# A change to a kernel

A Trainium2 kernel in raw Bass. Each change is traced through the code before it is run; then its result is given, and at the end why.

## The inputs

From the reference program:

~~~python
D_MODEL = 1024
BATCH = 1
SEQ = 256
DEPTH = 2
DEC_BATCH = 8
DEC_SEQ = 1
PAST_LEN = 1024
PAGE_SIZE = 128
HEAD_DIM = 64
MOBA_HEADS = 8
NSA_HEADS = 8
NSA_KV_HEADS = 2
NSA_GROUP = NSA_HEADS // NSA_KV_HEADS
ATTN_HEADS = MOBA_HEADS + NSA_HEADS
MOBA_BLOCK = 256
MOBA_TOPK = 3
CMP_BLOCK = 32
CMP_HIDDEN = 2 * HEAD_DIM
SEL_BLOCK = 64
SEL_TOPK = 16
WINDOW = 512
WIN_QBLOCK = 128
Q_CHUNK = 16
NUM_BUCKETS = 32
MAX_DISTANCE = 128
S5_GROUP_CH = 16
S5_GROUPS = D_MODEL // S5_GROUP_CH
S5_STATE = 64
DT_MIN = 0.001
DT_MAX = 0.1
D_FF = 4 * D_MODEL
N_ATTN_LAYERS = (DEPTH + 1) // 2
N_SSM_LAYERS = DEPTH // 2
MOBA_W = MOBA_HEADS * HEAD_DIM
NSA_Q_W = NSA_HEADS * HEAD_DIM
NSA_KV_W = NSA_KV_HEADS * HEAD_DIM
IN_COLS = 3 * MOBA_W + NSA_Q_W + 6 * NSA_KV_W + 3 * NSA_HEADS
SCALE = HEAD_DIM ** -0.5
EPS = 1e-6
kernel_name = "moba_nsa_s5_hybrid_step"
~~~

The reference program's inputs, by name, type and shape:

~~~text
x_prompt: float32 [1, 256, 1024]
x_sample: float32 [8, 1, 1024]
cache_moba_kv: float32 [1, 80, 128, 2, 8, 64]
cache_nsa_kv: float32 [1, 80, 128, 4, 2, 64]
state_nsa_win: float32 [1, 8, 512, 2, 2, 64]
state_s5: float32 [1, 8, 2, 64, 64]
page_table: int32 [8, 8]
c_prompt: float32 [1, 1024]
c_sample: float32 [8, 1024]
rel_bias: float32 [32, 16]
attn_norm_g: float32 [1, 1024]
attn_ada_w: float32 [1, 1024, 3072]
attn_ada_b: float32 [1, 3072]
attn_w_in: float32 [1, 1024, 2840]
attn_qk_g: float32 [1, 6, 64]
nsa_cmp_pos: float32 [1, 2, 32, 64]
nsa_cmp_w1: float32 [1, 2, 2048, 128]
nsa_cmp_w2: float32 [1, 2, 128, 64]
attn_w_out: float32 [1, 1024, 1024]
ssm_norm_g: float32 [1, 1024]
ssm_ada_w: float32 [1, 1024, 3072]
ssm_ada_b: float32 [1, 3072]
s5_a_re: float32 [1, 64, 64]
s5_a_im: float32 [1, 64, 64]
s5_log_dt: float32 [1, 64]
s5_b_re: float32 [1, 64, 64, 16]
s5_b_im: float32 [1, 64, 64, 16]
s5_c_re: float32 [1, 64, 16, 64]
s5_c_im: float32 [1, 64, 16, 64]
s5_d: float32 [1, 1024]
s5_w_glu: float32 [1, 1024, 2048]
mlp_norm_g: float32 [2, 1024]
mlp_ada_w: float32 [2, 1024, 3072]
mlp_ada_b: float32 [2, 3072]
mlp_w1: float32 [2, 1024, 4096]
mlp_w2: float32 [2, 4096, 1024]
~~~

## The kernel

This version passes the check below. Parts that the changes do not touch are left out, as marked.

~~~python
from contextlib import ExitStack
import concourse.bass as bass
from concourse import mybir
F32 = mybir.dt.float32
I32 = mybir.dt.int32
ALU = mybir.AluOpType
ACT = mybir.ActivationFunctionType
AX = mybir.AxisListType.X
DS = bass.DynSlice
P = 128
D = 1024
KC = D // P
TP, TS = 256, 8
T = TP + TS
PAST, PAGE = 1024, 128
PAGES = PAST // PAGE
# ... lines 17 to 20 left out
MQ, MK, MV, NQ, KCMP, VCMP, KSEL, VSEL, KWIN, VWIN, GATE = 0, 512, 1024, 1536, 2048, 2176, 2304, 2432, 2560, 2688, 2816
# ... lines 22 to 33 left out
C_ID, C_MB, C_G, C_DM, C_AM, C_NI, C_MC, C_OM, C_GT, C_JM, C_SL, C_ALL = 0, 128, 130, 138, 146, 150, 154, 162, 226, 290, 294, 303
TWO_PI_A, TWO_PI_B, TWO_PI_C = 6.28125, 0.0019350051879882812, 3.019916050561733e-07
ROUND = 12582912.0
def at(ap, *dims):
    return bass.AP(tensor=ap.tensor, offset=ap.offset, ap=[list(ap.ap[0])] + [list(d) for d in dims])
# ... lines 39 to 44 stand in the diff
def panel_full(seq):
    return 16 * (seq // SLOTS + 1)
def mlp_full(n):
# ... lines 48 to 50 left out
KVS = 8
KV_CMP, KV_MK, KV_MV, KV_SK, KV_WK, KV_SV, KV_WV, KV_END = 0, 32, 96, 160, 176, 184, 200, 208
def kv_full_value(seq):
    total = 0
    for n in range(seq % KVS, seq + 1, KVS):
        total += 32 if n < KV_MK else 64 if KV_SK <= n < KV_WK or KV_SV <= n < KV_WV else 16
    return total
class Signals:
    def __init__(self, sem):
# ... lines 60 to 67 left out
        self.small_tr = sem("small_tr")
# ... lines 69 to 82 left out
        self.mods_ready = sem("mods_ready")
# ... lines 84 to 115 left out
        self.p_ready = sem("p_ready")
        self.l_done = sem("l_done")
        self.pv_done = sem("pv_done")
        self.osum_ready = sem("osum_ready")
# ... lines 120 to 124 left out
        self.cp_ready = sem("cp_ready")
# ... lines 126 to 139 left out
        self.dve_step = sem("dve_step")
# ... lines 141 to 175 left out
        self.win_log = sem("win_log")
        self.bias_nsa = sem("bias_nsa")
# ... lines 178 to 187 left out
def program(nc, I, O):
    scratch = nc.dram_tensor("toeplitz_rows", [16, 384], F32).ap()
    with ExitStack() as ctx:
# ... lines 191 to 198 left out
        ones = sb("ones", [P, P])
        cst = sb("cst", [P, C_ALL])
# ... lines 201 to 208 left out
        def take(n, rows=P):
            a = arena[0:rows, used[0]:used[0] + n]
            used[0] += n
            return a
        z = take(2 * IN_COLS).rearrange("p (t c) -> p t c", t=2)
        zs = take(IN_COLS, TS)
        kv = take(KVS * 512).rearrange("p (s c) -> p s c", s=KVS)
        pbuf = take(2304)
        qb = take(8 * 512).rearrange("p (b c) -> p b c", b=8)
        bias = take(8 * 256).rearrange("p (h k) -> p h k", h=8)
        kvc = take(512)
        qkT = take(2048)
        qkg = take(384).rearrange("p (i d) -> p i d", i=6)
# ... lines 222 to 229 stand in the diff
        nmin, lrow, wrow = take(8), take(8), take(8)
        ssc, cw, m16, l16, s4 = take(8), take(16), take(16), take(16), take(256, 8)
        pcT = take(512, 8)
        dm, gt, s32 = take(8), take(8), take(32)
# ... lines 234 to 242 left out
        sqf = sq[:, :, :].rearrange("p k t -> p (k t)")
# ... lines 244 to 249 left out
        zs_part = qkT[:, 0:1024].rearrange("p (i c) -> p i c", i=2)
        hs32 = pbuf[:, 2048:2304].rearrange("p (k b) -> p k b", k=KC)
        pairs = arena[:, 0:8192]
# ... lines 253 to 259 stand in the diff
        actT = take(32 * T).rearrange("p (f t) -> p f t", f=32)
        BT = take(LAG * 2048).rearrange("p (e r k n) -> p e r k n", e=4, r=2, k=8)
        cosT = take(NT * STEPS).rearrange("p (e k t) -> p e k t", e=4, k=8)
        sinT = take(NT * STEPS).rearrange("p (e k t) -> p e k t", e=4, k=8)
# ... lines 264 to 287 left out
        X = arena[:, 0:NT * 2 * (STEPS + 1)].rearrange("p (q r t) -> p q r t", q=NT, r=2)
# ... lines 289 to 293 left out
        psum = ctx.enter_context(nc.psum_tensor("psum", [P, 8, 512], F32))
        bank = [psum[:, i, :] for i in range(8)]
        N = Signals(sem)
        ring_full = [sem(f"ring_full{i}") for i in range(SLOTS)]
        mlp_full_at = [sem(f"mlp_full{i}") for i in range(SLOTS)]
        kv_full = [sem(f"kv_full{i}") for i in range(KVS)]
        kv_free = [sem(f"kv_free{i}") for i in range(KVS)]
        block = ctx.enter_context(nc.Block())
        def pages_at(first, n):
            _, values = nc.values_load_multi_w_load_instructions(pt[0:1, DS(first, n)], [mybir.EngineType.SP], min_val=0, max_val=POOL - 1)
            return [DS(v, 1) for v in values]
        toeplitz = [bass.AP(tensor=scratch.tensor, offset=h0_ * 384, ap=[[1, P], [384, 8], [1, 256]]) for h0_ in (0, 8)]
        @block.sync
        def _(sp):
            sp.dma_start(pt[:], I["page_table"].rearrange("b (o p) -> o (b p)", o=1)).then_inc(N.c_loaded, 16)
            sp.dma_start(crow[0:1, :], I["c_prompt"]).then_inc(N.c_loaded, 16)
            sp.dma_start(crow[1:9, :], I["c_sample"]).then_inc(N.c_loaded, 16)
            sp.dma_start(cst[:], I["c_cst"]).then_inc(N.c_loaded, 16)
            for t in range(2):
                sp.dma_start(xrow[t], I["x_prompt"][0, t * P:(t + 1) * P, :]).then_inc(N.x_loaded, 16)
            sp.dma_start(xrow[2], I["x_sample"].rearrange("b t d -> (b t) d")).then_inc(N.x_loaded, 16)
# ... lines 315 to 329 left out
            for dst, src in small:
                sp.dma_start(dst, src).then_inc(N.small_loaded, 16)
            sp.wait_ge(N.c_loaded, 64)
            moba = I["cache_moba_kv"][0].rearrange("n p a h d -> n p (a h d)")
            nsa = I["cache_nsa_kv"][0].rearrange("n p a h d -> n p (a h d)")
            def moba_units(first, col, runs):
                with sp.Fori(0, TS) as r:
                    found = runs(r)
                    for j in range(KVS):
# ... lines 339 to 360 stand in the diff
                        found = pages_at(r * 16 + u * 2, 8)
                    sp.wait_ge(kv_free[u], r + 1)
                    for g in range(2):
                        sp.dma_start(kv[:, u, 256 * g:256 * g + 256], nsa[found[2 * (u % 4) + g], :, 0:256].rearrange("n p c -> (n p) c")
                                     ).then_inc(kv_full[u], 16)
            cmp_units(0)
            cmp_units(1)
            sp.wait_ge(N.bias_ev, 1)
            sp.dma_start(scratch, tz).then_inc(N.tz_stored, 16)
            sp.wait_ge(N.tz_stored, 16)
# ... lines 371 to 385 stand in the diff
                (s5row[:, 0, :], I["s5_a_re"][0].rearrange("(q j) n -> q (j n)", j=2)),
                (s5row[:, 1, :], I["s5_a_im"][0].rearrange("(q j) n -> q (j n)", j=2)),
# ... lines 388 to 397 left out
            for n, (dst, src) in enumerate(loads):
                sp.dma_start(dst, src).then_inc(N.s5_rows_loaded if n < 4 else N.s5_loaded, 16)
            sp.dma_start(O["win_sample"][0, :, 0:511].rearrange("b t a k d -> b (t a k d)"),
                         I["state_nsa_win"][0, :, 1:512].rearrange("b t a k d -> b (t a k d)")).then_inc(N.y_stored, 16)
            sp.wait_ge(N.fin_ev, 2)
            sp.dma_start(O["s5_prompt"][0, 0].rearrange("r (q j) n -> (r q) (j n)", j=2), finrow[0:64, 0, :]).then_inc(N.y_stored, 16)
            sp.dma_start(O["s5_sample"][0].rearrange("(a b) r (q j) n -> (b r q) a (j n)", b=2, j=2), finrow[:, 1:5, :]).then_inc(N.y_stored, 16)
            for t in range(3):
                sp.wait_ge(N.y_out_ev, 2 * (t + 1))
                dst = O["y_prompt"][0, t * P:(t + 1) * P, :] if t < 2 else O["y_sample"].rearrange("b t d -> (b t) d")
                sp.dma_start(dst, yrow[0:P if t < 2 else TS, t, :]).then_inc(N.y_stored, 16)
            sp.wait_ge(N.y_stored, 16 * 6)
        @block.gpsimd
        def _(pool):
            nc.gpsimd.memset(ones[:], 1.0).then_inc(N.ones_made, 1)
# ... lines 413 to 482 left out
        def max_of(br):
            return bank[4][:, 128:264] if br in (1, 2) else bank[2][:, 0:136]
# ... lines 485 to 492 stand in the diff
            return late1[:, i % 2]
        GROUPS = ((0, 16, 0), (NQ, 8, 16), (KSEL, 2, 24), (KWIN, 2, 26))
# ... lines 495 to 499 left out
        def _(pe):
# ... lines 501 to 507 left out
            def x_turn():
                pe.wait_ge(N.x_loaded, 48)
                for k in range(KC):
                    if k >= 2:
                        pe.wait_ge(N.x_ev, k - 1)
                    for t in range(3):
                        rows = P if t < 2 else TS
                        last = tr(bank[2 + k % 2][:, P * t:P * t + rows], xrow[t][:, P * k:P * k + P], rows)
                    last.then_inc(N.x_tr, 1)
            def small_turn():
# ... lines 518 to 520 left out
                tr(bank[6][:, 136:168], posrow, 32).then_inc(N.small_tr, 1)
# ... lines 522 to 556 left out
            def squares_part(n, k):
                cols = TP if n else T
# ... lines 559 to 561 left out
                if k == KC - 1:
                    if n:
                        pe.wait_ge(N.x_ready, n)
                        for g in range(4):
                            rows = slice(32 * g, 32 * g + 32)
# ... lines 567 to 643 left out
            for p in range(6):
# ... lines 645 to 653 left out
                for t in range(2):
# ... lines 655 to 660 left out
                    if t == 0:
                        pe.wait_ge(N.zs_rows, p + 1)
                        mm(samples[0:TS, 0:w], cst[:, C_SL:C_SL + TS], zs_part[:, p % 2, 0:w], start=True, stop=True).then_inc(N.zs_sum, 1)
# ... lines 664 to 681 left out
            mm(bank[0][:, 0:512], ones[:], s_raw, start=True, stop=True).then_inc(N.gate_sum, 1)
# ... lines 683 to 691 left out
            pe.wait_ge(N.cmp_ev, 4 * KVS + 1)
# ... lines 693 to 705 left out
            own_m, own_s, own_w = own[:, 0:64], own[:, 64:128], own[:, 128:192]
            def sums_max(br, last_dim, mine):
                pe.wait_ge(N.mx_in, br + 1)
                out = max_of(br)
                last = tr(out[0:64, 0:P], last_dim)
                if mine is not None:
                    last = tr(out[0:64, P:P + 8], mine, 8)
                last.then_inc(N.mx_tr, 1)
            def sums_spread(br):
                pe.wait_ge(N.mx_diag, br + 1)
                mm(spread_of(br), ones[0:64, :], diag, start=True, stop=True).then_inc(N.mx_bc, 1)
# ... lines 717 to 732 stand in the diff
            sums(0, own_m)
            def p_of(half, b4, pg):
                return pbuf[:, 1024 * half + 256 * b4 + 32 * pg:1024 * half + 256 * b4 + 32 * pg + 32]
            def moba_pv(r):
                for j in range(KVS):
                    seq, half, pg = KV_MV + KVS * r + j, j % 2, 4 * (r % 2) + j // 2
                    rows = slice(64 * half + 32 * (pg % 2), 64 * half + 32 * (pg % 2) + 32)
                    pe.wait_ge(kv_full[seq % KVS], kv_full_value(seq))
                    mm(bank[5][rows, 0:512], p_of(half, r // 2, pg), kv[:, seq % KVS, :],
                       start=(r == 0 and pg < 2), stop=(r == 7 and pg == 7)).then_inc(kv_free[seq % KVS], 1)
# ... lines 743 to 745 left out
            pe.wait_ge(N.mods_ready, 2)
# ... lines 747 to 778 left out
            def pair_rest(i):
# ... lines 780 to 791 left out
                if i >= 4:
# ... lines 793 to 798 left out
                    rows = slice(64 * (h % 2), 64 * (h % 2) + 64)
# ... lines 800 to 803 left out
                for pr in range(2):
                    if i < 4:
                        rows, v = slice(64 * pr, 64 * pr + 64), MV + 64 * (2 * i + pr)
                        first, final = True, True
                    else:
                        v = (VSEL, VWIN)[pr] + 64 * (h // 4)
                        first, final = False, pr == 1
# ... lines 811 to 814 left out
            def pair_step(i, first, end):
                if i < end:
                    pair_scores(i)
                if i > first:
                    pair_rest(i - 1)
            pe.wait_ge(N.qk_ev, 4)
            pe.wait_ge(N.kc_copied, 1)
            pe.wait_ge(N.mods_ready, 3)
# ... lines 823 to 831 left out
            last.then_inc(N.pv_done, 1)
            def turn_keys(n):
                seq = KV_SK + n
                pe.wait_ge(kv_full[seq % KVS], kv_full_value(seq))
                if n >= 2:
                    pe.wait_ge(N.keys_ev, n - 1)
                for x in range(4):
                    last = tr(bank[2 + n % 2][:, P * x:P * x + P], kv[:, seq % KVS, P * x:P * x + P])
                    if x == 0 and n:
                        last.then_inc(kv_free[(seq - 1) % KVS], 1)
                last.then_inc(N.keys_tr, 1)
            def score_keys(n):
                pe.wait_ge(N.keys_ev, n + 1)
                for x in range(4):
                    i = 4 * n + x
                    b, out = (i // 8, bank[6][:, 8 * i:8 * i + 8]) if n < 16 else (n - 16, bank[1][:, 8 * i - 256:8 * i - 248])
                    for g in range(4):
                        rows = slice(32 * g, 32 * g + 32)
                        last = mm(out[rows, :], keysT[:, n % 2, P * x + 32 * g:P * x + 32 * g + 32], qT[:, b, :], start=True, stop=True)
                        if n == 23 and x == g == 0:
                            last.then_inc(kv_free[(KV_SK + n) % KVS], 1)
                last.then_inc(N.keys_mm, 1)
            pe.wait_ge(N.zs_normed, 1)
            for h in range(NSA_H):
                last = mm(bank[0][64 * (h // GRP):64 * (h // GRP) + 64, 8 * h:8 * h + 8], zs[:, NQ + HD * h:NQ + HD * h + HD],
# ... lines 857 to 863 stand in the diff
                    pe.wait_ge(N.osum_ready, 1)
                    for c in range(4):
                        last = mm(bank[0][:, 8 * c:8 * c + 8], omoba[:, P * c:P * c + P], gt, start=True, stop=True)
# ... lines 867 to 878 left out
                elif n == 7:
                    pe.wait_ge(N.kcp_ev, 1)
                    sums_max(1, s_cs, None)
                elif n == 8:
                    sums_spread(1)
# ... lines 884 to 891 stand in the diff
                    ada(3, bank[0:1], bank[7], first=i, end=i + 1)
                if n == 19:
                    sums_max(2, m1, own_s)
# ... lines 895 to 910 left out
            pe.wait_ge(N.win_log, 1)
            pe.wait_ge(N.ada_row, 6 * 4)
            for h in range(NSA_H):
                r = slice(64 * (h % 2), 64 * (h % 2) + 64)
                for t in range(2):
                    last = mm(bank[h % 2][:, (t * 4 + h // 2) * 8:(t * 4 + h // 2) * 8 + 8],
# ... lines 917 to 952 stand in the diff
            for i in range(2):
                seq = SEQ["w_out"] + i
# ... lines 955 to 1069 left out
            def states_in(half):
                pe.wait_ge(N.u_ready, 1 + 2 * half)
                for kk in range(4):
                    for e in range(4):
                        for r in range(2):
                            c = TP * r + STEPS * kk
                            for g in range(4):
                                rows = slice(32 * g, 32 * g + 32)
# ... lines 1078 to 1082 left out
            def y_of(k):
                out = y_bank(k)
                for d in range(LAG - 1):
                    for e in range(4):
                        rows = slice(32 * e, 32 * e + 32)
# ... lines 1088 to 1104 left out
            for k in range(KC):
                for r in range(2):
                    for e in range(4):
                        c = 64 * k + 32 * r + 8 * e
                        for g in range(4):
                            rows = slice(32 * g, 32 * g + 32)
# ... lines 1111 to 1150 left out
            for t in range(3):
                rows = P if t < 2 else TS
# ... lines 1153 to 1157 left out
        def _(act):
            step = [0]
            def then(ins):
                step[0] += 1
                ins.then_inc(N.act_step, 1)
                act.wait_ge(N.act_step, step[0])
# ... lines 1164 to 1235 left out
            for p in range(6):
# ... lines 1237 to 1239 left out
                for t in range(2):
                    act.wait_ge(N.mm_done, 4 * W_IN_SEQ[p] + (4 if t else 1))
                    nc.scalar.copy(z[:, t, 512 * p:512 * p + w], bank[3 * (p % 2) + t][:, 0:w]).then_inc(N.z_ev, 1)
                    if t == 0:
                        act.wait_ge(N.zs_sum, p + 1)
                        nc.scalar.copy(zs[:, 512 * p:512 * p + w], bank[3 * (p % 2) + 2][0:TS, 0:w]).then_inc(N.z_ev, 1)
# ... lines 1246 to 1255 left out
            act.wait_ge(N.cmp_tr, 4 * KVS + 1)
# ... lines 1257 to 1262 left out
                         bias=pbias[:, kind:kind + 1])
            last.then_inc(N.gelu_ev, 1)
            def turn_evac(n0):
# ... lines 1266 to 1275 stand in the diff
            ada_evac(2, bank[2:4])
            act.wait_ge(N.head_sums, 3)
            f(at(ss, (28, 2), (1, 16)), at(ss, (28, 2), (1, 16)), ACT.Sqrt).then_inc(N.head_roots, 1)
# ... lines 1279 to 1283 left out
            def pair_exp(i):
                act.wait_ge(N.pr_log, i + 1)
                buf = sps[i % 2]
# ... lines 1287 to 1319 left out
            for kh in range(KVH):
                rows = slice(64 * kh, 64 * kh + 64)
# ... lines 1322 to 1324 left out
            f(gates_s, zs[:, GATE:GATE + 24], ACT.Sigmoid).then_inc(N.gates_ready, 1)
# ... lines 1326 to 1328 left out
            act.dma_start(bias, toeplitz[1]).then_inc(N.bias_nsa, 16)
# ... lines 1330 to 1347 left out
            f(s_cs, s_cs, ACT.Exp).then_inc(N.p_exp, 1)
# ... lines 1349 to 1356 left out
            act.wait_ge(N.cp_log, 1)
            f(s_cp, s_cp, ACT.Exp).then_inc(N.cp_exp, 1)
# ... lines 1359 to 1366 stand in the diff
                        between(m // 2)
                    act.wait_ge(N.mm_done, mlp_done(0) + 8 * seg + m + 1)
# ... lines 1369 to 1441 left out
            for t in range(3):
                rows = P if t < 2 else TS
# ... lines 1444 to 1448 left out
        def _(dve):
            step = [0]
            def then(ins):
                step[0] += 1
                ins.then_inc(N.dve_step, 1)
                dve.wait_ge(N.dve_step, step[0])
            tt, ts = nc.vector.tensor_tensor, nc.vector.tensor_scalar
            stt, red, cp = nc.vector.scalar_tensor_tensor, nc.vector.tensor_reduce, nc.vector.tensor_copy
            rcp = nc.vector.reciprocal
            def mods_evac(n):
                dve.wait_ge(N.ada_tr, 6 * (n + 1))
                src = bank[6 if n == 2 else 7]
# ... lines 1461 to 1463 left out
                stt(out=a, in0=a, scalar=1.0, in1=at(vT[:, GAIN_AT[n]:], (1, 8), (0, 9)), op0=ALU.add, op1=ALU.mult
                    ).then_inc(N.mods_ready, 1)
                dve.wait_ge(N.mods_ready, n + 1)
            def norm_root(n):
                dve.wait_ge(N.ssq_ready, n + 1)
                r = sq[:, 0, :]
                ts(r, bank[6][:, 0:T], 1.0 / D, EPS, ALU.mult, ALU.add).then_inc(N.r_ready, 1)
# ... lines 1471 to 1493 left out
            def add_out(n, src, k, gate, t8):
                stt(out=xT[:, k, 0:TP], in0=src[:, 0:TP], scalar=gate[:, 0:1],
                    in1=xT[:, k, 0:TP], op0=ALU.mult, op1=ALU.add)
                tt(t8, src[:, TP:T], gate[:, 1:9], ALU.mult).then_inc(N.out_free, 1)
            def add_samples(n, count):
# ... lines 1499 to 1502 left out
                else:
                    then(tt(xs, xs, tmp8x, ALU.add))
                    then(tt(tmp8x, xs, xs, ALU.mult))
                    red(ss8, at(cT[:, 0, 0:], (1, 8), (32, 8)), AX, ALU.add).then_inc(N.x_ready, 1)
# ... lines 1507 to 1509 left out
            for u in range(KVS):
                dve.sem_inc(kv_free[u], 1)
# ... lines 1512 to 1515 left out
            dve.wait_ge(N.small_tr, 1)
# ... lines 1517 to 1522 left out
            cp(biasC, bank[5][:, 128:136])
            cp(biasO, bank[5][0:8, 136:152])
# ... lines 1525 to 1530 stand in the diff
            for half in range(2):
                cp(dm[64 * half:64 * half + 64, :], cst[0:64, C_DM:C_DM + 8])
                for par in range(2):
                    rows = slice(64 * half + 32 * par, 64 * half + 32 * par + 32)
# ... lines 1535 to 1551 left out
            def head_norms(zv, ssv, groups, room, tiles, n):
                first = groups[0][2]
# ... lines 1554 to 1564 left out
                ts(part, part, 1.0 / HD, EPS, ALU.mult, ALU.add).then_inc(N.head_sums, 1)
                dve.wait_ge(N.head_roots, n)
                then(rcp(part, part))
            def scaled(zs_or_z, ssv, groups, gains, tiles):
                rows = TS if tiles == 1 else P
# ... lines 1570 to 1587 left out
            cp(hs32[:, :, 0:TS], hT[:, :, TP:T]).then_inc(N.padded_ready, 1)
# ... lines 1589 to 1591 left out
            ts(sss[:, 0:8], sss[:, 0:8], 1.0 / HD, EPS, ALU.mult, ALU.add).then_inc(N.head_sums, 1)
# ... lines 1593 to 1607 left out
            with dve.Fori(0, TS) as b:
                for pg in range(PAGES):
                    dve.wait_ge(kv_full[pg], b * 16 + kv_full_value(KV_MK + pg))
                    if pg % 2 == 0:
                        dve.wait_ge(N.scored, b * 4 + pg // 2 + 1)
                    tt(prod[:, 512 * (pg % 2):512 * (pg % 2) + 512], kv[:, pg, :], qb[:, DS(b, 1), :].rearrange("p b c -> p (b c)"),
                       ALU.mult).then_inc(kv_free[pg], 1)
                    if pg % 2:
                        dve.wait_ge(kv_free[pg], b + KV_MK // KVS + 2)
# ... lines 1617 to 1621 left out
            cp(m1[:, 0:1], s_raw[:, 0:1]).then_inc(N.moba_scored, 1)
# ... lines 1623 to 1632 left out
            nidx = at(cst[:, C_NI:], (0, 8), (1, 4), (0, 8))
            then(tt(w4.rearrange("p (b n h) -> p b n h", b=8, n=4), e4.rearrange("p (b n h) -> p b n h", b=8, n=4), nidx, ALU.mult))
            then(red(m1, at(w4, (32, 8), (1, 8), (8, 4)), AX, ALU.max))
            then(tt(e4.rearrange("p (b n h) -> p b n h", b=8, n=4), at(m1, (8, 8), (0, 4), (1, 8)), nidx, ALU.is_equal))
# ... lines 1637 to 1643 stand in the diff
                then(red(mx, max_of(br)[0:64, 0:P + (8 if mine is not None else 0)], AX, ALU.max))
                ts(diag, ident[0:64, 0:64], mx[:, 0:1], None, ALU.mult).then_inc(N.mx_diag, 1)
                dve.wait_ge(N.mx_bc, br + 1)
                if tiles:
                    v = at(src, (8 * tiles, 8), (8, tiles), (1, 8))
                    tt(v, v, at(spread_of(br), (8, 8), (0, tiles), (1, 8)), ALU.subtract)
                    tt(mine, mine, spread_of(br)[0:8, :], ALU.subtract).then_inc(N.log_ready, 1)
                else:
# ... lines 1652 to 1660 stand in the diff
            soft(0, s_log, 8, own[:, 0:64])
            mods_evac(1)
            dve.wait_ge(N.z_ev, 18)
            head_norms(zf, ss, GROUPS[0:1], sqf, 2, 3)
# ... lines 1665 to 1667 left out
            cp(kvc, bank[7][:, 0:512]).then_inc(N.kc_copied, 1)
# ... lines 1669 to 1682 left out
            def pair_log(i):
# ... lines 1684 to 1686 left out
                buf = sps[i % 2].rearrange("p (a c) -> p a c", a=2)
                head, per_row = (2 * i, 256) if i < 4 else (i - 4, 0)
# ... lines 1689 to 1693 left out
                red(at(nm[:, 1:], (2, 2)), buf[:, :, P:384], AX, ALU.min).then_inc(N.pr_log, 1)
            def pair_scale(i):
# ... lines 1696 to 1701 left out
                buf = sps[i % 2].rearrange("p (a c) -> p a c", a=2)
                tt(buf[:, :, 0:P], buf[:, :, 0:P], at(w, (2, 2), (0, P)), ALU.mult)
                tt(buf[:, :, P:384], buf[:, :, P:384], at(w[:, 1:], (2, 2), (0, 256)), ALU.mult).then_inc(N.pr_p, 1)
# ... lines 1705 to 1709 left out
                        pair_log(i)
            dve.wait_ge(N.bias_back, 16)
            dve.wait_ge(N.z_stored, 16)
# ... lines 1713 to 1720 stand in the diff
                    then(tt(rec, rec, gcol[:, br - 1:br], ALU.mult))
            def turned(n):
# ... lines 1723 to 1733 stand in the diff
            then(tt(sqf[0:8, 256:384], kvp[:, 0:P], kvp[:, 0:P], ALU.mult))
            red(ssc[:, 0:4], sqf[:, 0:256].rearrange("p (h d) -> p h d", d=64), AX, ALU.add)
            then(red(ssc[0:8, 4:6], sqf[0:8, 256:384].rearrange("p (h d) -> p h d", d=64), AX, ALU.add))
            ts(ssc[:, 0:4], ssc[:, 0:4], 1.0 / HD, EPS, ALU.mult, ALU.add)
            ts(ssc[0:8, 4:6], ssc[0:8, 4:6], 1.0 / HD, EPS, ALU.mult, ALU.add).then_inc(N.kc_ss, 1)
# ... lines 1739 to 1757 left out
                     in1=at(biasC, (0, 2), (1, 8)), op0=ALU.mult, op1=ALU.add))
            then(tt(s_cs.rearrange("p (a b h) -> p a b h", a=2, b=4), at(cw, (8, 2), (0, 4), (1, 8)),
                    at(cst[:, C_AM:], (0, 2), (1, 4), (0, 8)), ALU.add))
# ... lines 1761 to 1778 stand in the diff
            for src, c0 in enumerate((KSEL, KWIN)):
                for t in range(2):
                    last = cp(zdup[:, t, src].rearrange("p h (r d) -> p h r d", r=2), at(z[:, t, c0:], (64, 2), (0, 2), (1, 64)))
            last.then_inc(N.zdup_ready, 1)
            dve.wait_ge(N.keys_mm, 16)
            then(logits(s_log, bank[6][:, 0:512], 8, 0, 1))
# ... lines 1785 to 1790 stand in the diff
            s3 = s_cp.rearrange("p (i n) -> p i n", n=8)
            then(red(m16, s3, AX, ALU.max))
            then(ts(m16, m16, -1e20, None, ALU.max))
# ... lines 1794 to 1796 left out
            then(ts(l16, l16, 1e-30, None, ALU.max))
            then(rcp(l16, l16))
            then(tt(l16.rearrange("p (a t h) -> p a t h", a=2, t=2), l16.rearrange("p (a t h) -> p a t h", a=2, t=2),
# ... lines 1800 to 1809 stand in the diff
                dve.wait_ge(N.mm_done, mm_value)
                add_out(n, src, k, mods[:, n, 16 + k], tmp8x[:, k, :])
# ... lines 1812 to 1821 left out
            def mlp_out(n, layer, it):
                for m in range(4):
                    dve.wait_ge(N.mm_done, it * 16 + mlp_done(PANEL["w2_%d" % layer]) + 8 * (m // 2) + 7 + m % 2)
                    src, k = psum[:, m, :], DS(it * 4 + m, 1)
# ... lines 1826 to 1844 left out
            ts(sv(7), sv(7), 3.1415925, -3.1415925, ALU.min, ALU.max).then_inc(N.s5_ang, 1)
# ... lines 1846 to 1920 left out
            for r in range(2):
                for hb in range(2):
                    src = bank[4 + 2 * r + hb][:, 0:512].rearrange("p (a c) -> p a c", c=16)
# ... lines 1924 to 1930 left out
            for m in range(1, LAG):
                for half in range(2):
                    tiles = slice(16 * half, 16 * half + 16)
# ... lines 1934 to 2016 left out
            def states_out(half, e, turned):
                p1, p2 = t12[:, e % 2, 0], t12[:, e % 2, 1]
                x = X[:, 16 * half:16 * half + 16].rearrange("p (k e) r t -> p k e r t", e=4)[:, :, e, :, 1:STEPS + 1]
                tiles = lambda ap: ap.rearrange("p (k t) -> p k t", k=4)
# ... lines 2021 to 2032 left out
            def y_evac(k):
                dve.wait_ge(N.y_mm, 2 * (k // 2) + 2)
                by_token = lambda ap: at(ap, (1, STEPS), (STEPS, LAG))
                src = bank[(1, 2, 4, 5)[k // 2]][:, TP * (k % 2):]
# ... lines 2037 to 2110 left out
def kernel(**inputs):
# ... lines 2112 to 2117 left out
    ins = {n[3:]: nc.dram_tensor(n, a.shape, mybir.dt.from_np(a.dtype), kind="ExternalInput").ap() for n, a in arrays.items()}
# ... lines 2119 to 2122 left out
~~~

## The check

Each version is built for the chip and then run in the instruction-level simulator with its race detector on. The run must end, and the outputs must be finite and agree with the reference within bounds. A version can fail by a data race, a semaphore race, a deadlock, NaN or inf, wrong values, a read of memory that it has not written, or a refusal by the build. The simulator fills memory that was never written with NaN and refuses most reads of bytes that still belong to an earlier tile.

## Change 1, to the kernel above

~~~diff
--- before.py
+++ after.py
@@ -39,6 +39,7 @@
 SLOTS = 4
 SEQ = dict(ada0=0, cmp=6, cmp_p=20, ada2=22, ada3=28, w_out=34)
 W_IN_SEQ, ADA1_SEQ = (8, 9, 11, 13, 15, 17), (10, 12, 14, 16, 18, 19)
+W_ORDER = (0, 4, 1, 5, 2, 6, 3, 7)
 ADA3_AT = (11, 13, 15, 17, 19, 21)
 MLP_START = 36
 PANEL = dict(w1_0=0, w2_0=16, glu=32, w1_1=40, w2_1=56)
@@ -222,8 +223,8 @@
         spt = take(1536)
         biasP, biasC, biasO, biasCP = take(128), take(8), take(16, 8), take(128)
         s_win, own = take(256), take(192, 8)
-        m1, mx, diag, lsum, lrec = take(64), take(1, 64), take(64, 64), take(64), take(1)
-        gcol, gtmp = take(3, 64), take(24, 64)
+        m1, mx, diag, lsum, lrec = take(64), take(1, 64), take(64, 64), take(64), take(3)
+        gcol, gtmp, zero32 = take(3), take(24), take(32)
         ss, sss, gates, gates_s = take(56), take(28, 8), take(48), take(24, 8)
         posT, pbias, w2c = take(32), take(2), take(128)
         kvp, kpd, kcTp, s_cs, s_cp = take(256, 8), take(256, 8), take(16), take(64), take(128)
@@ -253,7 +254,8 @@
         p_pairs = kvc
         sp_, pT = spt[:, 0:768], spt[:, 768:1536]
         sps, pTs = (sp_, z[:, 0, 0:768]), (pT, z[:, 1, 0:768])
-        otmp, oacc, obr = z[0:64, 1, 768:896], z[0:64, 0, MV:MV + 512], z[0:64, 1, MV:MV + 512]
+        otmp, oacc, obr = z[:, 1, 768:896], z[:, 0, MV:MV + 512], z[:, 1, MV:MV + 512]
+        wbuf = sqf[:, 0:2048]
         omoba = z[:, 0, MV:MV + 512]
         zdup = spt[:, 0:1024].rearrange("p (t s h c) -> p t s h c", t=2, s=2, h=2)
         used[0] = 0
@@ -339,22 +341,22 @@
                         sp.wait_ge(kv_free[j], r + first // KVS + 1)
                         sp.dma_start(kv[:, j, :], moba[found[j], :, col:col + 512].rearrange("n p c -> (n p) c")
                                      ).then_inc(kv_full[j], 16)
-            def nsa_units(first, col):
+            def nsa_units(first, col, runs):
                 with sp.Fori(0, 2) as r:
                     for u in range(KVS):
                         if u % 2 == 0:
-                            found = pages_at(r * 32 + u * 4, 8)
+                            found = runs(r, u)
                         sp.wait_ge(kv_free[u], r + first // KVS + 1)
                         for g in range(4):
                             sp.dma_start(kv[:, u, g * P:(g + 1) * P],
                                          nsa[found[4 * (u % 2) + g], :, col:col + P].rearrange("n p c -> (n p) c")
                                          ).then_inc(kv_full[u], 16)
-            def window_units(first, which):
-                for b in range(TS):
-                    sp.wait_ge(kv_free[b], first // KVS + 1)
-                    sp.dma_start(kv[:, b, :].rearrange("p (t c) -> p t c", t=4),
+            def window_units(first, which, order):
+                for n, b in enumerate(order):
+                    sp.wait_ge(kv_free[n], first // KVS + 1)
+                    sp.dma_start(kv[:, n, :].rearrange("p (t c) -> p t c", t=4),
                                  I["state_nsa_win"][0, b, :, which].rearrange("(t p) k d -> p t (k d)", p=P)
-                                 ).then_inc(kv_full[b], 16)
+                                 ).then_inc(kv_full[n], 16)
             def cmp_units(r):
                 for u in range(KVS):
                     if u % 4 == 0:
@@ -371,15 +373,15 @@
             sp.dma_start(bias, toeplitz[0]).then_inc(N.bias_back, 16)
             cmp_units(2)
             cmp_units(3)
-            def in_turn(r):
-                low, high = (pages_at(r * 4 + first, 4) for first in (0, 4 * PAGES))
+            def in_turn(at_page):
+                low, high = (pages_at(at_page + first, 4) for first in (0, 4 * PAGES))
                 return [p for pair in zip(low, high) for p in pair]
             moba_units(KV_MK, 0, lambda r: pages_at(r * 8, 8))
-            moba_units(KV_MV, 512, in_turn)
-            nsa_units(KV_SK, 256)
-            window_units(KV_WK, 0)
-            nsa_units(KV_SV, 384)
-            window_units(KV_WV, 1)
+            moba_units(KV_MV, 512, lambda r: in_turn(r * 4))
+            nsa_units(KV_SK, 256, lambda r, u: pages_at(r * 32 + u * 4, 8))
+            window_units(KV_WK, 0, range(TS))
+            nsa_units(KV_SV, 384, lambda r, u: in_turn(r * 16 + 2 * u))
+            window_units(KV_WV, 1, W_ORDER)
             sp.wait_ge(N.x_ready, 1)
             sp.wait_ge(N.z_stored, 16 * 6)
             loads = [
@@ -485,8 +487,8 @@
         def spread_of(br):
             return bank[4][:, 320:384] if br in (1, 2) else bank[3][:, 0:64]
         def l_of(br):
-            c = 0 if br else 400
-            return bank[4][0:64 if br else P, c:c + 1]
+            c = (400, 0, 0, 1)[br]
+            return bank[4][:, c:c + 1]
         def ada_row(i):
             return hT[:, 4 + 2 * (i % 2):6 + 2 * (i % 2), 0:TP]
         def late_row(i):
@@ -717,16 +719,12 @@
             def sums(br, mine):
                 pe.wait_ge(N.p_ready, br + 1)
                 l = l_of(br)
-                if br == 0:
-                    for half in range(2):
-                        for par in range(2):
-                            rows, cols = slice(64 * half + 32 * par, 64 * half + 32 * par + 32), slice(32 * half, 32 * half + 32)
-                            mm(l[rows, :], lsum[:, cols], ones[:, 0:1], start=True, stop=False)
+                for half in range(2):
+                    for par in range(2):
+                        rows, cols = slice(64 * half + 32 * par, 64 * half + 32 * par + 32), slice(32 * half, 32 * half + 32)
+                        last = mm(l[rows, :], (s_cs if br == 1 else lsum)[:, cols], ones[:, 0:1], start=True, stop=mine is None)
+                        if mine is not None:
                             last = mm(l[rows, :], mine[:, cols], ones[0:8, 0:1], start=False, stop=True)
-                else:
-                    last = mm(l, s_cs if br == 1 else lsum, ones[:, 0:1], start=True, stop=mine is None)
-                    if mine is not None:
-                        last = mm(l, mine, ones[0:8, 0:1], start=False, stop=True)
                 last.then_inc(N.l_done, 1)
             sums_max(0, m1, own_m)
             sums_spread(0)
@@ -857,7 +855,11 @@
                           ident[0:TS, 0:TS], start=True, stop=True)
             last.then_inc(N.q_bc, 1)
             pe.wait_ge(N.gates_ready, 1)
-            mm(bank[1][0:64, 0:24], cst[0:8, C_GT:C_GT + 64], gates_s, start=True, stop=True).then_inc(N.small_tr, 1)
+            for half in range(2):
+                for par in range(2):
+                    rows = slice(64 * half + 32 * par, 64 * half + 32 * par + 32)
+                    last = mm(bank[1][rows, 0:24], cst[0:8, C_GT + 32 * half:C_GT + 32 * half + 32], gates_s, start=True, stop=True)
+            last.then_inc(N.small_tr, 1)
             def beside_keys(n):
                 if n == 1:
                     pe.wait_ge(N.q_bc_ev, 9)
@@ -884,8 +886,10 @@
                 elif n == 10:
                     sums(1, None)
                     for half in range(2):
-                        last = mm(bank[5][32 * half:32 * half + 32, 0:P], s_cs[:, 32 * half:32 * half + 32],
-                                  kvc[:, 256 + P * half:256 + P * half + P], start=True, stop=True)
+                        for par in range(2):
+                            rows = slice(64 * half + 32 * par, 64 * half + 32 * par + 32)
+                            last = mm(bank[5][rows, 0:P], zero32 if par else s_cs[:, 32 * half:32 * half + 32],
+                                      kvc[:, 256 + P * half:256 + P * half + P], start=True, stop=True)
                     last.then_inc(N.pv_done, 1)
                 if n in ADA3_AT:
                     i = ADA3_AT.index(n)
@@ -917,36 +921,48 @@
                               qkT[r, TP * (h // 2) + P * t:TP * (h // 2) + P * t + P], kcTp[r, 8 * (h // 4):8 * (h // 4) + 8],
                               start=True, stop=True)
             last.then_inc(N.cp_mm, 1)
-            def pages_pv(br, mine, vcol, units, tiles):
-                if br == 3:
-                    sums_max(br, m1, mine)
-                    sums_spread(br)
-                sums(br, mine)
-                for u in range(units[1] - units[0]):
-                    seq = units[0] + u
-                    pe.wait_ge(kv_full[seq % KVS], kv_full_value(seq))
-                    for g in range(4):
-                        b, pg = divmod(4 * u + g, tiles)
-                        last = mm(bank[5][32 * (b // 4):32 * (b // 4) + 32, 0:P], p_of(b // 4, b % 4, pg),
-                                  kv[:, seq % KVS, P * g:P * g + P], start=(b % 4 == 0 and pg == 0), stop=False)
-                    last.then_inc(kv_free[seq % KVS], 1)
-                    if br == 2 and u % 2:
-                        if u == 1:
-                            pe.wait_ge(N.cp_ready, 1)
-                            pe.wait_ge(N.mods_ready, 4)
-                            pe.wait_ge(N.bias_nsa, 16)
-                        pair_step(4 + u // 2, 4, 12)
-                if br == 2:
-                    pair_step(12, 4, 12)
+            def page_pv(buf, b, pg, v, c, first, final):
+                half, par = b // 4, pg % 2
+                at_col = 1024 * half + 256 * (b % 4) + 32 * pg
+                return mm(bank[5][64 * half + 32 * par:64 * half + 32 * par + 32, c:c + P], buf[:, at_col:at_col + 32], v,
+                          start=first, stop=final)
+            def own_pv(mine, vcol, c):
                 for half in range(2):
-                    last = mm(bank[5][32 * half:32 * half + 32, 0:P], mine[:, 32 * half:32 * half + 32],
+                    last = mm(bank[5][64 * half:64 * half + 32, c:c + P], mine[:, 32 * half:32 * half + 32],
                               zs[:, vcol:vcol + P], start=False, stop=True)
                 last.then_inc(N.pv_done, 1)
-            pages_pv(2, own_s, VSEL, (KV_SV, KV_WV), 8)
-            pages_pv(3, own_w, VWIN, (KV_WV, KV_END), 4)
+            pe.wait_ge(N.pv_done, 2)
             pe.wait_ge(N.osum_ready, 2)
+            sums_max(3, m1, own_w)
+            sums(2, own_s)
+            for u in range(16):
+                seq = KV_SV + u
+                pe.wait_ge(kv_full[seq % KVS], kv_full_value(seq))
+                for g in range(4):
+                    b, pg = u // 4 + 4 * (g % 2), 2 * (u % 4) + g // 2
+                    last = page_pv(pbuf, b, pg, kv[:, seq % KVS, P * g:P * g + P], 0, u == 0, u == 15 and pg % 2 == 1)
+                last.then_inc(kv_free[seq % KVS], 1)
+                if u == 0:
+                    sums_spread(3)
+                if u % 2:
+                    if u == 1:
+                        sums(3, own_w)
+                        pe.wait_ge(N.cp_ready, 1)
+                        pe.wait_ge(N.mods_ready, 4)
+                        pe.wait_ge(N.bias_nsa, 16)
+                    pair_step(4 + u // 2, 4, 12)
+            for u in range(0, 8, 2):
+                for n in (u, u + 1):
+                    pe.wait_ge(kv_full[(KV_WV + n) % KVS], kv_full_value(KV_WV + n))
+                for t in range(4):
+                    for n in (u, u + 1):
+                        last = page_pv(wbuf, W_ORDER[n], t, kv[:, (KV_WV + n) % KVS, P * t:P * t + P], P, u == 0 and t < 2, u == 6 and t == 3)
+            own_pv(own_s, VSEL, 0)
+            own_pv(own_w, VWIN, P)
+            pair_step(12, 4, 12)
+            pe.wait_ge(N.osum_ready, 3)
             for c in range(4):
-                last = mm(bank[0][:, 8 * c:8 * c + 8], oacc[:, P * c:P * c + P], cst[0:64, C_G:C_G + 8], start=True, stop=True)
+                last = mm(bank[0][:, 8 * c:8 * c + 8], oacc[:, P * c:P * c + P], gt, start=True, stop=True)
             last.then_inc(N.osum_mm, 1)
             pe.wait_ge(N.pr_oev, 8)
             pe.wait_ge(N.oTs_ready, 2)
@@ -1266,10 +1282,10 @@
                 for g in range(4):
                     act.wait_ge(N.qk_tr, n0 + g + 1)
                     nc.scalar.copy(qkT[:, 512 * g:512 * g + 512], bank[2 + g % 2][:, 0:512]).then_inc(N.qk_ev, 1)
-            def exp_pages(br, src, tiles, mine):
+            def exp_pages(br, src, tiles, mine, buf=pbuf):
                 act.wait_ge(N.log_ready, br + 1)
                 for half in range(2):
-                    f(at(pbuf[:, 1024 * half:], (264, 4), (32, tiles), (1, 8)),
+                    f(at(buf[:, 1024 * half:], (264, 4), (32, tiles), (1, 8)),
                       at(src[:, 32 * tiles * half:], (8 * tiles, 4), (8, tiles), (1, 8)), ACT.Exp)
                 f(mine, mine, ACT.Exp).then_inc(N.p_exp, 1)
             exp_pages(0, s_log, 8, own[:, 0:64])
@@ -1359,8 +1375,8 @@
             act.wait_ge(N.z_normed, 2)
             act.dma_start(O["nsa_prompt"].rearrange("(t p) c -> p t c", p=P), z[:, :, KCMP:KCMP + 512]).then_inc(N.z_stored, 16)
             act.dma_start(O["win_prompt"].rearrange("(t p) c -> p t c", p=P), z[:, :, KWIN:KWIN + 256]).then_inc(N.z_stored, 16)
+            exp_pages(3, s_win, 4, own[:, 128:192], wbuf)
             pair_steps(4, 12)
-            exp_pages(3, s_win, 4, own[:, 128:192])
             def relu_first(seg, between=lambda e: None):
                 for m in range(8):
                     if m % 2 == 0:
@@ -1525,6 +1541,7 @@
             for par in range(2):
                 last = cp(at(biasCP[:, 64 * par:], (32, 2), (8, 4), (1, 8)), at(bank[5][:, 152 + par:], (64, 2), (2, 4), (8, 8)))
             last.then_inc(N.bias_ev, 1)
+            nc.vector.memset(zero32, 0.0)
             cp(s4.rearrange("p (b i) -> p b i", b=8), at(ident[0:8, 0:8], (1, 8), (0, 32)))
             for g in range(4):
                 cp(s32[32 * g:32 * g + 32, :], ident[32 * g:32 * g + 32, 32 * g:32 * g + 32])
@@ -1637,7 +1654,7 @@
             ts(e4, e4, NEG, None, ALU.mult)
             then(logits(s_log, s_raw, 8, 0, 0))
             then(tt(at(s_log, (16, 32), (8, 2), (1, 8)), at(s_log, (16, 32), (8, 2), (1, 8)), at(e4, (8, 32), (0, 2), (1, 8)), ALU.add))
-            def soft(br, src, tiles, mine):
+            def soft(br, src, tiles, mine, buf=pbuf):
                 if tiles:
                     red(m1, at(src, (8 * tiles, 8), (1, 8), (8, tiles)), AX, ALU.max).then_inc(N.mx_in, 1)
                 dve.wait_ge(N.mx_tr, br + 1)
@@ -1652,9 +1669,11 @@
                     tt(src, src, spread_of(br), ALU.subtract).then_inc(N.log_ready, 1)
                 dve.wait_ge(N.p_exp, br + 1)
                 if tiles:
+                    if br == 3:
+                        dve.wait_ge(N.l_done, 3)
                     for half in range(2):
                         last = red(lsum[:, 32 * half:32 * half + 32].rearrange("p (b h) -> p b h", b=4),
-                                   at(pbuf[:, 1024 * half:], (264, 4), (1, 8), (32, tiles)), AX, ALU.add)
+                                   at(buf[:, 1024 * half:], (264, 4), (1, 8), (32, tiles)), AX, ALU.add)
                     last.then_inc(N.p_ready, 1)
                 else:
                     ts(m1[:, 0:1], m1[:, 0:1], 0.0, None, ALU.mult).then_inc(N.p_ready, 1)
@@ -1713,8 +1732,7 @@
             pair_steps(0, 4)
             def weights(br):
                 dve.wait_ge(N.l_done, br + 1)
-                dve.wait_ge(N.pv_done, br + 1)
-                rec = lrec[0:64 if br else P]
+                rec = lrec[:, max(br - 1, 0):max(br, 1)]
                 then(ts(rec, l_of(br), 1e-30, None, ALU.max))
                 then(rcp(rec, rec))
                 if br:
@@ -1723,11 +1741,12 @@
                 dve.wait_ge(N.osum_mm, n + 1)
                 cp(hT[:, 4 * n:4 * n + 4, TP:T], bank[0][:, 0:32].rearrange("p (c b) -> p c b", c=4)).then_inc(N.oTs_ready, 1)
             weights(0)
+            dve.wait_ge(N.pv_done, 1)
             stt(out=omoba.rearrange("p (h d) -> p h d", d=64), in0=bank[5][:, 0:512].rearrange("p (h d) -> p h d", d=64),
                 scalar=lrec[:, 0:1], in1=at(dm, (1, 8), (0, 64)), op0=ALU.mult, op1=ALU.mult).then_inc(N.osum_ready, 1)
             dve.wait_ge(N.small_tr, 2)
-            then(tt(gtmp.rearrange("p (h j) -> p h j", j=3), bank[1][0:64, 0:24].rearrange("p (h j) -> p h j", j=3),
-                    at(cst[0:64, C_DM:], (1, 8), (0, 3)), ALU.mult))
+            then(tt(gtmp.rearrange("p (h j) -> p h j", j=3), bank[1][:, 0:24].rearrange("p (h j) -> p h j", j=3),
+                    at(dm, (1, 8), (0, 3)), ALU.mult))
             red(gcol, at(gtmp, (1, 3), (3, 8)), AX, ALU.add).then_inc(N.small_ev, 1)
             turned(0)
             tt(sqf[:, 0:256], kvc[:, 0:256], kvc[:, 0:256], ALU.mult)
@@ -1761,18 +1780,21 @@
             ts(m1[:, 0:1], m1[:, 0:1], 0.0, None, ALU.mult).then_inc(N.mx_in, 1)
             soft(1, s_cs, 0, None)
             def nsa_out(br):
-                weights(br)
-                head = otmp[:, 0:P]
-                then(ts(head, bank[5][0:64, 0:P], lrec[0:64, 0:1], None, ALU.mult))
+                dve.wait_ge(N.pv_done, br + 1)
+                head, c = otmp[:, 0:P], P if br == 3 else 0
+                then(ts(head, bank[5][:, c:c + P], lrec[:, br - 1:br], None, ALU.mult))
                 o3 = (oacc if br == 1 else obr).rearrange("p (k g d) -> p k g d", k=2, g=4)
-                then(tt(o3, at(head, (64, 2), (0, 4), (1, 64)), at(cst[0:64, C_DM:], (4, 2), (1, 4), (0, 64)), ALU.mult))
+                last = tt(o3, at(head, (64, 2), (0, 4), (1, 64)), at(dm, (4, 2), (1, 4), (0, 64)), ALU.mult)
                 if br > 1:
-                    ins = tt(oacc, oacc, obr, ALU.add)
-                    if br == 3:
-                        ins.then_inc(N.osum_ready, 1)
-                    else:
-                        then(ins)
+                    then(last)
+                    last = tt(oacc, oacc, obr, ALU.add)
+                if br == 2:
+                    then(last)
+                else:
+                    last.then_inc(N.osum_ready, 1)
+            weights(1)
             nsa_out(1)
+            dve.wait_ge(N.osum_ready, 2)
             head_norms(zf, ss, GROUPS[1:], sqf, 2, 5)
             then(scaled(z_heads, ss, GROUPS[1:], GAINS[2:], 2))
             dve.sem_inc(N.z_normed, 1)
@@ -1785,6 +1807,7 @@
             soft(2, s_log, 8, own[:, 64:128])
             dve.wait_ge(N.keys_mm, 24)
             logits(s_win, bank[1][:, 256:512], 4, 4, 1).then_inc(N.win_log, 1)
+            then(nc.vector.memset(wbuf, 0.0))
             dve.wait_ge(N.cp_mm, 1)
             then(stt(out=s_cp.rearrange("p (a c) -> p a c", a=2), in0=psum[:, 0:2, 0:64], scalar=SCALE,
                      in1=biasCP.rearrange("p (a c) -> p a c", a=2), op0=ALU.mult, op1=ALU.add))
@@ -1800,10 +1823,13 @@
                     at(gates, (3, 2), (24, 2), (6, 4)), ALU.mult))
             tt(s3, s3, at(l16, (1, 16), (0, 8)), ALU.mult).then_inc(N.cp_ready, 1)
             mods_evac(3)
+            dve.wait_ge(N.win_log, 1)
+            soft(3, s_win, 4, own[:, 128:192], wbuf)
+            weights(2)
+            weights(3)
             dve.wait_ge(N.bias_nsa, 16)
             pair_steps(4, 12)
             nsa_out(2)
-            soft(3, s_win, 4, own[:, 128:192])
             nsa_out(3)
             turned(1)
             def static_out(n, k, mm_value, src):
~~~

### Trace

1. Hunks in order:
- `W_ORDER` is added.
- `lrec` widens to 3 columns, `gcol` and `gtmp` go to 128 rows, and `zero32` is added.
- `otmp`, `oacc`, `obr` go to 128 rows; `wbuf` aliases `sqf[:, 0:2048]`.
- SP: `nsa_units` takes `runs`, `window_units` takes `order`; the selected V pages and the V windows arrive reordered.
- `l_of`: bank 4 columns 400, 0, 0, 1, now 128 rows.
- `sums` writes four quadrants for every branch.
- Gates are spread over four quadrants of bank 1; branch 1 PV fills four quadrants of bank 5 with `zero32`.
- PE: `pages_pv` becomes an interleaved sequence, selected in bank 5 columns 0:128 and window in 128:256.
- ACT: `exp_pages(3)` moves before the pairs and writes `wbuf`.
- DVE: `zero32` memset, `soft` with `buf`, `weights` split from `nsa_out`, `wbuf` memset, `soft(3)` and both weights before the pairs.

2. Space. `lrec` 1 to 3 and `zero32` 32 add 34 floats per partition. `gcol` and `gtmp` reserve the same columns as before, as `take` counts columns. Growth is 136 bytes; no total can be formed. `zero32` is written right after `bias_ev`, long before PE n == 10; `s_cs` passing through DVE and `p_ready` 2 orders it.

3. Page order. For selected V, `in_turn(r*16 + 2*u)` at r=0, u=0 gives pages 0,32,1,33,2,34,3,35. Unit 0 holds 0,32,1,33. PE at u=0 computes b = 0,4,0,4 and pg = 0,0,1,1, which matches. At u=1, b = 0,4,0,4 and pg = 2,2,3,3, using found[4..7], pages 2,34,3,35. At u=15, b = 3 and 7, pg = 6,7; SP r=1, slots 6,7 start at 16+12=28, so slot 7 holds 30,62,31,63. It matches. V windows: slot n holds sample `W_ORDER[n]`, and PE uses `W_ORDER[n]`. It matches.

4. Does moving `sums_max(3)` ahead of `sums(2)` deadlock? It waits `mx_in` 4, from the first reduction of `soft(3)`. DVE reaches that after `soft(2)`, `cp_mm`, `cp_exp`, `mods_evac(3)` and `win_log`. PE issues `cp_mm` earlier, and ACT places `cp_exp` earlier. None needs `l_done` 3. Next, DVE needs `mx_bc` 4: PE does `sums(2)`, u=0 and `sums_spread(3)`. Then ACT must reach `exp_pages(3)`, now before its pairs. `l_done` 3 is already issued. No cycle.

5. `lsum` is overwritten by `soft(3)` while `sums(2)` reads it? `if br == 3: dve.wait_ge(N.l_done, 3)` closes that. `m1` is rewritten after `mx_tr` 3, and `diag` after `mx_bc` 3.

6. `wbuf`. `head_norms` on `sqf` precedes `then(memset(wbuf, 0.0))` on DVE. ACT writes only after `log_ready` 4, and PE reads after `p_ready` 4 through `sums(3)`. The zero gaps between blocks come from the memset. Later uses of `sq` lie in lines left out.

7. Banks 2 and 3 around `sums_max(3)` and `sums_spread(3)`. DVE reads `max_of(3)` before `mx_diag` 4 and `spread_of(3)` before `log_ready` 4. The first `pair_step` follows `sums(3)`, which waits `p_ready` 4, so the pairs cannot overwrite either early.

8. Bank 4 around the two denominators. `sums(2)` writes column 0 in all four quadrants and brings `l_done` to 3. DVE then ends `soft(3)` with `last.then_inc(N.p_ready, 1)`, value 4, and goes to `weights(2)`: `dve.wait_ge(N.l_done, 3)` is already met, so `then(ts(rec, l_of(br), 1e-30, ...))` reads `bank[4][:, 0:1]`, all 128 partitions. PE at u == 1 runs `sums(3, own_w)`: it waits `p_ready` 4, then `mm(l[rows, :], ...)` writes `bank[4][:, 1:2]` in the same quadrants. Does anything place the read before the write?

9. PE needs only `p_ready` 4, raised by the instruction before the read on DVE. DVE needs only `l_done` 3, raised before the write. `l_done` 4 is first awaited in `weights(3)`, after the read. `cp_ready` and `mods_ready` waits stand after `sums(3)` on PE and carry earlier DVE work. So a DVE read and PE writes of bank 4, same quadrants, are unordered. Column 1 keeps the bytes apart, but the Trainium skill's PSUM page states that two engines on one bank and quadrant collide even at disjoint columns, and asks for guards by bank.

10. Does the kernel elsewhere guard by bank? `pe.wait_ge(N.win_log, 1)` stands before the `cp_mm` products into bank 1 columns 0:64, while DVE's window logits read bank 1 columns 256:512. `y_evac` likewise waits for both halves of its bank. In the old order `weights(2)` and the `sums` of branch 3 were held apart, since PE's `sums_max(3)` waited for `mx_in` 4, raised after `nsa_out(2)`.

11. Bank 5 flags. Selected products start at u=0: rows 0, 64, 32, 96, once per quadrant. The window products at u == 0, t < 2 start at columns 128:256 of the same four quadrants. By the same skill page (PSUM) a start clears the written bits over the whole 2 KiB bank in each quadrant, so columns 0:128 lose theirs. `own_pv(own_s, VSEL, 0)` follows with `start=False`; on rows 0:32 and 64:96 it overwrites the selected sum where it should add. On a chip, by that page, the even selected pages are lost from branch 2, which gives finite wrong values on every schedule.

12. Remaining places. `gt` in the final sum has 128 rows, as `oacc` has, and the `pe.wait_ge(N.osum_ready, 3)` count fits: 1 from moba, 2 from branch 1, 3 from branch 3. The pair outputs' banks are left out.

13. Two faults stand. The bank 4 overlap is met first, at `sums(3)` beside `weights(2)`, and an ordering check meets it whatever the timing, if it counts by bank. The bank 5 clearing comes later and is certain. The forecast is a data race as a PSUM bank conflict, with the bank 5 fault as the fallback if the check counts by bytes.

Verdict before the run: it fails with a data race (chance of passing: 4 in 100).

### Result

The version failed with a data race.

~~~text
PsumBankConflict: PSUM bank conflict (core 0): PE WRITE(psum) and the earlier DVE READ(psum) both use PSUM bank 4, partitions 0-31, and nothing orders them: the earlier instruction is DVE instruction #378 and engine PE is only synchronized with DVE instructions through #377.
Prior Instruction I-9275 : DVE TensorScalarPtr wait:S[l_done]>=3 out=[dt.float32@sb_arena_set+26466:[[28672, 128], [1, 1]]] in=[dt.float32@psum_set+2048:[[4096, 128], [1, 1]], 0.000000000000000000000000000001] op0=AluOpType.max reverse0=False op1=AluOpType.bypass reverse1=False apply_transpose=False is_tensor_scalar_addr=False is_scalar_tensor_tensor=False is_tensor_tensor_scan=False negate_second_output=False  update:S[dve_step]++1
Current Instruction I-5013 :  PE Matmult wait:S[p_ready]>=4 out=[dt.float32@psum_set+2049:[[4096, 32], [1, 1]]] in=[dt.float32@sb_ones_set:[[128, 128], [1, 1]], dt.float32@sb_arena_set+26401:[[28672, 128], [1, 32]]] start_tensor_calc=True stop_tensor_calc=False tile_size=(128, 32) tile_position=(0, 0) 
~~~

## Trying a fix

Step 9: #378 is `weights(2)` reading bank 4; `p_ready` 4 covers only #377. The read belongs before that signal. Step 11's bank 5 clearing needs `own_pv(own_s, VSEL, 0)` before the window starts. Same slip: `pv_done` 3 lets `nsa_out(2)` read bank 5 beside window products; wait for 4.

~~~diff
--- before.py
+++ after.py
@@ -952,4 +952,5 @@
                         pe.wait_ge(N.bias_nsa, 16)
                     pair_step(4 + u // 2, 4, 12)
+            own_pv(own_s, VSEL, 0)
             for u in range(0, 8, 2):
                 for n in (u, u + 1):
@@ -958,5 +959,4 @@
                     for n in (u, u + 1):
                         last = page_pv(wbuf, W_ORDER[n], t, kv[:, (KV_WV + n) % KVS, P * t:P * t + P], P, u == 0 and t < 2, u == 6 and t == 3)
-            own_pv(own_s, VSEL, 0)
             own_pv(own_w, VWIN, P)
             pair_step(12, 4, 12)
@@ -1671,5 +1671,5 @@
                 if tiles:
                     if br == 3:
-                        dve.wait_ge(N.l_done, 3)
+                        weights(2)
                     for half in range(2):
                         last = red(lsum[:, 32 * half:32 * half + 32].rearrange("p (b h) -> p b h", b=4),
@@ -1781,5 +1781,5 @@
             soft(1, s_cs, 0, None)
             def nsa_out(br):
-                dve.wait_ge(N.pv_done, br + 1)
+                dve.wait_ge(N.pv_done, 2 if br == 1 else 4)
                 head, c = otmp[:, 0:P], P if br == 3 else 0
                 then(ts(head, bank[5][:, c:c + P], lrec[:, br - 1:br], None, ALU.mult))
@@ -1826,5 +1826,4 @@
             dve.wait_ge(N.win_log, 1)
             soft(3, s_win, 4, own[:, 128:192], wbuf)
-            weights(2)
             weights(3)
             dve.wait_ge(N.bias_nsa, 16)
~~~

`weights(2)` keeps its `l_done` 3 wait and completes before `p_ready` 4. The selected group closes in every quadrant before a window start clears bits. `pv_done` still counts to 4, and PE reaches it without needing `nsa_out(2)`, so no cycle appears. Space is unchanged. The remaining risk is a later conflict in the pairs or in the reuse of `sqf`, which the first fault could have hidden. Chance of passing: 80 in 100.

The patched version passed the check.

The run confirms that the patched version passes; it was not run on a chip. The patch cures the reported conflict by placing the bank 4 read before `p_ready` 4, giving up the overlap of `weights(2)` with `sums(3, own_w)`. The bank 5 edits were not tested alone.

## Why change 1 failed

Two engines conflict per bank and quadrant, even at disjoint columns; the rule comes from the message and from the Trainium skill's PSUM page. In the earlier kernel `mx_in` 4 came after `nsa_out(2)`, so `sums_max(3)` held PE back. A run on a chip can be harmed: by that page, two such accesses that overlap in time raise `PSUM_COLLISION`, and a colliding read mostly gets wrong data.

The trace in hindsight. The forecast was right. Steps 8 and 9 decided it. Step 1, read literally, is wrong on `zero32`: only the quadrants with `par` 1 take it, and the other two take `s_cs`. Step 13's count of two faults is too low: the trace missed `nsa_out(2)` reading bank 5 while `own_pv(own_w, VWIN, P)` writes it, and the failing run did not reach that point. That nothing else holds `nsa_out(2)` back until then rests on the left-out body of the DVE's `pair_steps`. The patched version orders the two by `pv_done` 4.

The result settles step 13's doubt whether the checker counts by bank: it does. Step 11's second fault was not run, because the race stopped the version first; by the code and the PSUM page it is real, and the patched version lacks it because the selected group ends before the window starts.

Steps 6 and 12 left later uses of `sq` and the pair outputs' banks to omitted lines. Step 10's `y_evac` remark likewise rests on the omitted body of `y_of`.

To carry over. When a change lets one branch's PSUM sums start before another branch's are read, check by bank and quadrant that a wait orders the two engines' accesses, even at separate columns. When accumulations share a bank and quadrant, check that no start falls between another group's first product and its last add.
